# A change to a kernel

A Trainium2 kernel in raw Bass. Each change is traced through the code before it is run; then its result is given, and at the end why.

## The inputs

From the reference program:

~~~python
D_MODEL = 1024
BATCH = 1
SEQ = 256
DEPTH = 1
CHUNK = 64
PLE_DIM = 256
BRANCH_WIDTH = D_MODEL // 2
N_BRANCH = 4
SG_BLOCK = 128
SG_GROUPS = 4
SG_WIDTH = BRANCH_WIDTH
GLA_HEADS = 4
GLA_DK = 64
GLA_DV = BRANCH_WIDTH // GLA_HEADS
GLA_RANK = 16
GLA_TAU = 16.0
ATT_HEADS = 8
ATT_HD = BRANCH_WIDTH // ATT_HEADS
ATT_BAND = 9
MAX_REL = 256
REL_TABLE = CHUNK + MAX_REL
CONV_WIDTH = BRANCH_WIDTH
CONV_K = 31
D_FF = 4 * D_MODEL
EPS = 1e-6
NEG_INF = -1e30
IN_SPLITS = (SG_WIDTH, SG_WIDTH,
             GLA_HEADS * GLA_DK, GLA_HEADS * GLA_DK, GLA_HEADS * GLA_DV, GLA_HEADS * GLA_DV, GLA_RANK,
             ATT_HEADS * ATT_HD, ATT_HEADS * ATT_HD, ATT_HEADS * ATT_HD,
             CONV_WIDTH, CONV_WIDTH)
IN_COLS = 2 * SG_WIDTH + 2 * GLA_HEADS * GLA_DK + 2 * GLA_HEADS * GLA_DV + GLA_RANK + 3 * ATT_HEADS * ATT_HD + 2 * CONV_WIDTH
M_HEADS = 4
M_HEAD_DIM = 128
M_WIDTH = M_HEADS * M_HEAD_DIM
M_CONV = 4
M_CHUNK = 64
A_HEADS = 8
A_HEAD_DIM = 64
N_MOD = 6
def setup_inputs(seed=0):
    out = dict(first_inputs(seed))
    for name, value in second_inputs(seed + 1).items():
        if name != "x":
            out[name + "_2"] = value
    return out
def setup_inputs(seed=0):
    import zlib
    import numpy as np
    out = dict(_drawn_inputs(seed))
    spreads = {}
    factors = {'sg_ln_g': 4.262,
     'sg_ln_b': 8.0,
     'gla_b_a': 4.42,
     'gla_norm_g': 3.788,
     'conv_dw_b': 4.11,
     'conv_ln_g': 3.356,
     'conv_ln_b': 8.0,
     'b_gate': 8.0,
     'norm3_g': 8.0,
     'b_ple_gate': 8.0,
     'ada_b_2': 2.75,
     'norm1_g_2': 8.0,
     'norm2_g_2': 8.0,
     'normf_g_2': 26.611,
     'conv_b_2': 175.21,
     'm_norm_g_2': 31.552}
    for name, (base, spread) in spreads.items():
        noise = np.random.default_rng([zlib.crc32(name.encode()), seed]).standard_normal(out[name].shape)
        drawn = base * np.exp(spread * noise) if base else spread * noise
        out[name] = jnp.asarray(drawn.astype(out[name].dtype))
    for name, factor in factors.items():
        out[name] = (out[name] * factor).astype(out[name].dtype)
    return out
~~~

## The kernel

This version passes the check below. Parts that the changes do not touch are left out, as marked.

~~~python
from contextlib import ExitStack
import numpy as np
import concourse.bass as bass
from concourse import mybir
F32 = mybir.dt.float32
F32R = mybir.dt.float32r
I32 = mybir.dt.int32
ALU = mybir.AluOpType
ACT = mybir.ActivationFunctionType
AXX = mybir.AxisListType.X
D = 1024
T = 256
KD = 8
SLAB = 8
# ... lines 15 to 59 left out
    f("w_down_2", (0,), 0, 8, NF2)
    return p
NAMES = (["v", "gv", "gk", "cg", "ca", "ga", "u", "gq", "gr", "aq", "ak", "av",
# ... lines 63 to 69 stand in the diff
def main_banks():
    out, n = {}, 0
    for name, (kind, w, lead, c0, m, K) in zip(NAMES, plan()):
# ... lines 73 to 88 left out
    off, at = {}, 0
# ... lines 90 to 119 left out
def slab_ends():
    out, u = {}, 0
    for name, (kind, w, lead, c0, m, K) in zip(NAMES, plan()):
# ... lines 123 to 128 left out
            u += m // 128 * K
            if u % SLAB == 0:
                out[name, 0] = out[name, 1] = u // SLAB - 1
# ... lines 132 to 138 stand in the diff
    "sg": ([14, 14], [8, 11, 12, 15, 16, 22, 24, 25, 26], [9, 23, 24]),
    "gla": ([19, 26, 28, 30, 32, 33, 34, 39], [20, 22, 24, 27, 29, 31, 36, 38, 41, 43],
            [20, 21, 22, 26, 33, 34, 37, 39, 42]),
# ... lines 142 to 144 left out
    "conv": ([73, 78], [*(n for n in range(18, 70) if n not in (36, 41, 63, 64)), 72, 75, 76, 79, 80, 81, 82, 83],
             [73, 75, 78, 79, 80, 81, 82]),
    "trig": ([], [98, 100, 102, 104, 106, 108], [104, 110]),
# ... lines 148 to 167 stand in the diff
}
WARM = 10
TAPS = [3] * 13 + [4] * 2 + [5] * 3 + [3, 2] + [1] * 10 + [2] * 7 + [3] * 11
class Signal:
    def __init__(self, h):
        self.h, self.n, self.value, self.fixed = h, 0, {}, False
    def up(self, *name, by=1):
        self.n += by
        for each in (name if isinstance(name[0], tuple) else (name,)):
            self.value[each] = self.n
        return self.h, by
    def at(self, *name):
        return self.h, self.value[name] if self.fixed else 0
# ... lines 181 to 185 left out
    def wait_ge(self, h, value):
        if self.seen.get(h.name, 0) < value:
            self.seen[h.name] = value
            self.engine.wait_ge(h, value)
# ... lines 190 to 194 left out
def build(nc, A, out):
# ... lines 196 to 199 left out
    EVENTS, ENDS = events(), slab_ends()
    steps = [{}, {}, {}]
    for name, after in STEPS.items():
        for of, each in zip(steps, after if isinstance(after, tuple) else (after,) * 3):
# ... lines 204 to 211 left out
    with ctx:
        def sb(name, shape, dt=F32, c=ctx):
            return c.enter_context(nc.sbuf_tensor(name, shape, dt))
        every = []
        def signals(names):
            of = [Signal(ctx.enter_context(nc.semaphore(name))) for name in names.split()]
# ... lines 218 to 227 left out
        H = sb("H", [128, KD, T])
# ... lines 229 to 236 left out
        nrm = sb("nrm", [128, 5 * T])
        acc, aw, std = nrm[:, 0:T], nrm[:, T:2 * T], nrm[:, 2 * T:3 * T]
        rbc, rbc2 = nrm[:, 3 * T:4 * T], nrm[:, 4 * T:5 * T]
        hv = [t512[i][:, j * T:(j + 1) * T] for i in range(2) for j in range(2)]
        banks = [ctx.enter_context(nc.psum_tensor(f"bank{i}", [128, 512], F32)) for i in range(8)]
# ... lines 242 to 248 left out
        merged = s1("merged", [128, 8, T])
# ... lines 250 to 254 left out
        Zhi, Zlo = (Yhi[1], Yhi[2]), (Ylo[1], Ylo[2])
# ... lines 256 to 283 left out
        ple = s2("ple", [128, 8, T])
# ... lines 285 to 300 left out
        mpad = s3("mpad", [128, 8, 3 + T])
# ... lines 302 to 307 left out
        a8 = s3("a8", [128, 8, T])
# ... lines 309 to 327 left out
        a8r = (a8r0, a8r1)
# ... lines 329 to 337 left out
        def col(name, i=0, p=slice(0, 128)):
            return cols[p, COFF[name] + i:COFF[name] + i + 1]
# ... lines 340 to 344 left out
        half = lambda j: slice(j * T, (j + 1) * T)
# ... lines 346 to 353 left out
        hi, lo_v, mm, drained_s, drained_v = signals("hi lo_v mm drained_s drained_v")
        sq, added, summed, root, rstd = signals("sq added summed root rstd")
# ... lines 356 to 363 left out
        emb_s, emb_v, emb_m = signals("emb_s emb_v emb_m")
# ... lines 365 to 369 left out
        gate_s, merge_v, merge_s = signals("gate_s merge_v merge_s")
        res_v, trig_v, trig_s = signals("res_v trig_v trig_s")
        ada_v, ada_s, ada_pe, red_v, mod_v, mod_s = signals("ada_v ada_s ada_pe red_v mod_v mod_s")
        r2_v, aw_v, aw_pe, aw_s, rb_v = signals("r2_v aw_v aw_pe aw_s rb_v")
        shift_s, shift_v, mqk_v, mqk_s = signals("shift_s shift_v mqk_v mqk_s")
        fin_v, fin_s, ifg_v, ifg_s, ifg_pe = signals("fin_v fin_s ifg_v ifg_s ifg_pe")
        ml_v, ml_s, ml_pe, rope_v = signals("ml_v ml_s ml_pe rope_v")
        turn_in = signals("turn0 turn1")
# ... lines 378 to 383 left out
        main = {of: banks[n] for of, n in main_banks().items()}
        def drained(name, p):
            return (drained_s if drained_s.has(name, p) else drained_v).at(name, p)
        def sync_program(sp):
            w = Waiting(sp)
            def load_slab(s):
# ... lines 390 to 392 left out
                sp.dma_start(raw[:, s % NRAW, :], A["stream"][s]).then_inc(*raw_in[s % NRAW].up(s, by=16))
            def fetch(n):
                if n < 48:
                    if n >= 3:
                        w.wait_ge(*ada_v.at(n - 3))
                    else:
                        w.wait_ge(*gla_s.at("hi", 3))
                        w.wait_ge(*gla_v.at("lo", 3))
                        w.wait_ge(*gla_pe.at("o", 1))
                    sp.dma_start(araw[:, n % 3, :], A["ada"][n % 8, :, (n // 8) * 1024:(n // 8) * 1024 + 1024]
                                 ).then_inc(*ar_in[n % 3].up(n, by=16))
            def ada():
                fetch(0)
                fetch(1)
                for n in range(48):
# ... lines 408 to 421 stand in the diff
                load_slab(s)
            sp.dma_start(cols[:, 8:NCOL], A["cols"][:, 8:NCOL]).then_inc(*cols_in.up("in", by=16))
            load_slab(4)
            load_slab(5)
            sp.dma_start(mats[:, :], A["mats"]).then_inc(*mats_in.up("in", by=16))
            load_slab(6)
            for name in NAMES:
                if name == "gq":
                    sp.dma_start(TB[:, :, :], A["TB"]).then_inc(*tb_in.up("in", by=16))
                if name == "ff1":
                    w.wait_ge(*mm.at("wo", 3))
                    sp.dma_start(posi, A["pos"]).then_inc(*pos_in.up("in", by=16))
                    sp.dma_start(pT, A["pT"]).then_inc(*pT_in.up("in", by=16))
                if name == "mq0":
                    w.wait_ge(*mm.at("pg", 3))
# ... lines 437 to 455 left out
        def tensor_program(pe):
# ... lines 457 to 548 left out
            def att():
# ... lines 550 to 565 left out
                for hp in range(4):
                    for hf in range(2):
                        b, sp = banks[6 + hf], pbuf[hf][0]
# ... lines 569 to 665 left out
            def att2():
# ... lines 667 to 679 left out
                for hp in range(4):
                    for hf in range(2):
                        b, sp = banks[5 + hf], pbuf2[hf][0]
# ... lines 683 to 707 left out
            tasks = {"r1": r1(), "r4": r4(), "conv": conv(), "sg": sg(), "gla": gla(), "att": att(), "sums": sums(), "r2": r2(),
                     "A": normed(), "ifg": ifg_task(), "mlstm": mlstm(), "att2": att2()}
            def ready(name, k):
# ... lines 711 to 714 left out
                if name == "br0":
                    w.wait_ge(*sg_s.at("hi", k // 2))
                    w.wait_ge(*sg_v.at("lo", k // 2))
                    return Yhi[0][:, k, :], Ylo[0][:, k, :]
                if name == "br1":
                    w.wait_ge(*gla_s.at("hi", k))
                    w.wait_ge(*gla_v.at("lo", k))
                    return Yhi[2][:, k, :], Ylo[2][:, k, :]
                if name == "br3":
                    w.wait_ge(*conv_s.at("hi", k))
                    w.wait_ge(*conv_v.at("lo", k))
                    return Yhi[0][:, k, :], Ylo[0][:, k, :]
                if name == "br2":
                    w.wait_ge(*att_s.at("hi", k))
# ... lines 729 to 736 stand in the diff
                    w.wait_ge(*ga_s.at(of, k))
                    w.wait_ge(*ga_v.at(of, k))
                    return Ahi[:, k, :], Alo[:, k, :]
# ... lines 740 to 742 left out
                    return Fhi[:, k, :], Flo[:, k, :]
                if name == "ple":
# ... lines 745 to 751 stand in the diff
                    w.wait_ge(*shift_v.at("pg", T + 1))
                    return hib[:, k, :], lob[:, k, :]
                if name == "pa":
                    w.wait_ge(*att2_s.at("hi", k))
                    w.wait_ge(*att2_v.at("lo", k))
                    return Yahi[:, k, :], Yalo[:, k, :]
                if name == "pm":
                    w.wait_ge(*ml_s.at("hi", k))
                    w.wait_ge(*ml_v.at("lo", k))
                    return Ymhi[:, k, :], Ymlo[:, k, :]
                if name == "wo2":
                    w.wait_ge(*merge2_s.at(k // 2))
                    w.wait_ge(*merge2_v.at("lo", k // 2))
                    return Mhi[:, k, :], Mlo[:, k, :]
                if name in ("zg0", "zu0"):
                    w.wait_ge(*ah_s.at("wo2", k))
                    w.wait_ge(*ah_v.at("wo2", k))
                    w.wait_ge(*shift_s.at("wo2", T + 1))
                    w.wait_ge(*shift_v.at("wo2", T + 1))
# ... lines 771 to 773 left out
                    w.wait_ge(*xu_v.at(k // 2))
                    return Uhi[:, k, :], Ulo[:, k, :]
# ... lines 776 to 782 stand in the diff
                    w.wait_ge(*xa_s.at(k))
                    w.wait_ge(*xa_v.at(k))
                return Ahi[:, k, :], Alo[:, k, :]
            u, held = 0, []
            def bank(name, p):
                if (name, p) in ASIDE:
                    return banks[ASIDE[name, p]]
                if len(held) >= 3:
                    w.wait_ge(*drained(*held[-3]))
# ... lines 792 to 806 left out
            def first_product(name):
                nonlocal u
                _, _, _, _, m, K = PLAN[name]
                bs = [bank(name, tt) for tt in range(2)]
                ts = [slice(tt * 128, (tt + 1) * 128) for tt in range(2)]
                for k in range(K):
# ... lines 813 to 825 left out
                    for tt in range(2):
                        i = pe.matmul(bs[tt][:, 0:m], xh[:, ts[tt]], wl, start=False, stop=k == K - 1)
                        of = [(name, tt)] * (k == K - 1) + [("slab", u // SLAB - 1)] * (tt == 1 and u % SLAB == 0)
# ... lines 829 to 836 left out
            for name in NAMES[1:]:
                kind, _, _, _, m, K = PLAN[name]
                if kind == "T":
                    bs = [bank(name, tt) for tt in range(2)]
                    for k in range(K):
                        xh, xl = ready(name, k)
                        wh, wl = weights(m // 128)
                        for tt in range(2):
                            o, ts, last = bs[tt][:, 0:m], slice(tt * 128, (tt + 1) * 128), k == K - 1
# ... lines 846 to 848 left out
                            of = [(name, tt)] * last + [("slab", u // SLAB - 1)] * (tt == 1 and u % SLAB == 0)
                            if of:
                                i.then_inc(*mm.up(*of))
# ... lines 852 to 854 left out
                wide = name in WIDE
                for p in range(-(-m // 2)):
# ... lines 857 to 865 stand in the diff
                        os = [b[:, half(j)] for j in range(2)]
                    for k in range(K):
                        xh, xl = ready(name, k)
                        for j in range(nt):
# ... lines 870 to 876 left out
                            of = [(name, p)] * last + [("slab", u // SLAB - 1)] * (u % SLAB == 0)
                            if of:
                                i.then_inc(*mm.up(*of))
# ... lines 880 to 896 left out
        def vector_program(v):
# ... lines 898 to 1001 left out
            def sg():
# ... lines 1003 to 1019 left out
                for gp in range(2):
                    w.wait_ge(*sg_pe.at(gp))
                    for n in range(2):
                        bv = banks[(4, 7)[gp]][:, :].rearrange("p (g n i) -> p g n i", g=2, n=2)[:, :, n, :]
                        ov = o[gp].rearrange("p (g n i) -> p g n i", g=2, n=2)[:, :, n, :]
                        bias = bc1[:, 1280 + gp * 256:1280 + gp * 256 + 256].rearrange("p (g i) -> p g i", g=2)
                        v.tensor_tensor(ov, bv, bias, ALU.add).then_inc(*sg_v.up("add", gp, n))
# ... lines 1027 to 1233 left out
            def xb():
# ... lines 1235 to 1240 left out
            def normed():
                w.wait_ge(*sq.at("A", 1))
                v.tensor_tensor(t512[0][:, :], t512[0][:, :], t512[1][:, :], ALU.add).then_inc(*added.up("A", 1))
                yield
                for p in (2, 3):
                    w.wait_ge(*added.at("A", p - 1))
                    w.wait_ge(*sq.at("A", p))
                    v.tensor_tensor(t512[0][:, :], t512[0][:, :], t512[1][:, :], ALU.add).then_inc(*added.up("A", p))
# ... lines 1249 to 1251 left out
            def final():
                w.wait_ge(*rstd.at("A"))
                for k in range(8):
                    v.scalar_tensor_tensor(out=H[:, k, :], in0=H[:, k, :], scalar=col("fg", k), in1=rbc,
                                           op0=ALU.mult, op1=ALU.mult).then_inc(*res_v.up("fin", k))
                    if k % 2:
                        yield
            def emb():
                for p in range(4):
                    ahead("pg", p, lambda k: modg[:, k:k + 1], hib, lob)
                    weighted(p)
# ... lines 1263 to 1270 stand in the diff
                            y, o = mpad[:, ct, c:c + T], mqk[:, ct, :]
                            if c == 0:
                                v.tensor_scalar(o, y, col("c2w", 4 * ct), col("c2b", ct), ALU.mult, ALU.add
                                                ).then_inc(*mqk_v.up(p, c, j))
                            else:
                                w.wait_ge(*mqk_v.at(p, c - 1, j))
                                v.scalar_tensor_tensor(out=o, in0=y, scalar=col("c2w", 4 * ct + c), in1=o,
# ... lines 1278 to 1298 left out
            def mlstm():
# ... lines 1300 to 1312 left out
                for hp in range(2):
# ... lines 1314 to 1388 left out
                    for i in HF:
                        h = 2 * hp + i
                        w.wait_ge(*ml_s.at("hi", h))
                        v.tensor_tensor(Ymlo[:, h, :], hsc[:, i, 1, :], Ymhi[:, h, :].bitcast(F32), ALU.subtract
# ... lines 1393 to 1402 stand in the diff
                    for j in range(2):
                        i = v.tensor_tensor(a8[:, 2 * p + j, :], a8[:, 2 * p + j, :], cosT[:, :], ALU.mult)
                    i.then_inc(*rope_v.up("c", p))
                    w.wait_ge(*rope_v.at("c", p))
# ... lines 1407 to 1415 stand in the diff
                     "r2": r2(), "xb": xb(), "A": normed(), "emb": emb(), "final": final(), "mconv": mconv(), "ifg": ifg_task(), "mlstm": mlstm(),
                     "rope": rope(), "att2": att2(), "x4": x4()}
            def scaled_low(k, g, hi_, lo_, tile=None):
                return v.scalar_tensor_tensor(out=lo_[:, k, 0:T], in0=H[:, k if tile is None else tile, :], scalar=g,
                                              in1=hi_[:, k, 0:T].bitcast(F32), op0=ALU.mult, op1=ALU.subtract)
            def gain(tag, p, of):
                w.wait_ge(*(drained_v if tag == "wo" else res_v).at(tag, p))
                for k in (2 * p, 2 * p + 1):
                    w.wait_ge(*ga_s.at(tag, k))
                    scaled_low(k, col(of, k), Ahi, Alo).then_inc(*ga_v.up((tag, k)))
            def ahead(tag, p, g, hi_, lo_):
                w.wait_ge(*(drained_v if tag == "wo2" else res_v).at(tag, p))
# ... lines 1428 to 1444 left out
            def gate_pair(name, p, b):
                g, mg = gates[:, 2 * p:2 * p + 2, :], merged[:, 2 * p:2 * p + 2, :]
                w.wait_ge(*gate_s.at(name[2], p // 2))
                if name == "br0":
# ... lines 1449 to 1474 stand in the diff
                for j in range(2):
                    v.tensor_tensor(sg_[:, 0, half(j)], bs[j][:, 0:T], rbc, ALU.mult)
                for j in range(2):
                    i = v.tensor_copy(shb[:, j:j + 1], bs[j][:, T:T + 1])
                i.then_inc(*drained_v.up(("zg0", 0)))
            def fin_zu():
                fin_zg()
                w.wait_ge(*mm.at("zu0", 0))
                w.wait_ge(*x4_v.at(7))
                bs, t = [main["zu0", 0], banks[5]], t512[1]
                for j in range(2):
                    v.tensor_tensor(t[:, half(j)], bs[j][:, 0:T], rbc, ALU.mult)
                for j in range(2):
                    i = v.tensor_copy(shb[:, 2 + j:3 + j], bs[j][:, T:T + 1])
                i.then_inc(*drained_v.up(("zu0", 0)))
# ... lines 1490 to 1503 left out
            def after_pair(name, p, b):
# ... lines 1505 to 1521 left out
                elif name == "ff1":
                    for q in ((p - 1, p) if p == 15 else (p - 1,)):
                        if q >= 0:
                            w.wait_ge(*xf_s.at(q))
                            v.tensor_tensor(flat(Flo, q), t512[1 - q % 2][:, :], flat(Fhi, q).bitcast(F32),
                                            ALU.subtract).then_inc(*xf_v.up(q))
                elif name == "ff2":
                    w.wait_ge(*mm.at(name, p))
                    w.wait_ge(*r2_v.at("sq"))
                    for j in range(2):
                        i = v.tensor_tensor(ftmp[:, half(j)], b[:, half(j)], rbc2, ALU.mult)
                    i.then_inc(*drained_v.up((name, p)))
                    w.wait_ge(*drained_v.at(name, p))
                    v.tensor_tensor(H[:, pair, :], H[:, pair, :], ftmp[:, :].rearrange("p (j t) -> p j t", j=2), ALU.add
                                    ).then_inc(*res_v.up(name, p))
                    gain("ff2", p, "n3g")
                    add_squares("r3", p, t512[0])
                elif name == "pg":
                    t = araw[:, p % 3, 0:512]
# ... lines 1541 to 1556 stand in the diff
                elif name == "mv":
                    w.wait_ge(*mm.at(name, p))
                    w.wait_ge(*bc2_in.at("in"))
                    v.tensor_tensor(mv[:, p, :], b[:, :], bc2[:, :], ALU.add).then_inc(*drained_v.up((name, p)))
                elif name == "pm":
                    w.wait_ge(*mm.at(name, p))
                    w.wait_ge(*gab_s.at(p // 2))
                    v.tensor_tensor(mg2[:, pair, :], pairv(b), gab[:, pair, :], ALU.mult
                                    ).then_inc(*drained_v.up((name, p)))
                elif name == "pa":
                    g, mg = gab[:, 8 + 2 * p:10 + 2 * p, :], mg2[:, pair, :]
                    w.wait_ge(*mm.at(name, p))
                    w.wait_ge(*gab_s.at(2 + p // 2))
                    v.tensor_tensor(g, pairv(b), g, ALU.mult).then_inc(*drained_v.up((name, p)))
                    w.wait_ge(*drained_v.at(name, p))
                    v.tensor_tensor(mg, mg, g, ALU.add).then_inc(*merge2_v.up(p))
# ... lines 1573 to 1604 left out
                    v.tensor_tensor(Blo[:, :, :], pT, Bhi[:, :, :].bitcast(F32), ALU.subtract).then_inc(*emb_v.up("lo"))
# ... lines 1606 to 1623 left out
            for q in range(2):
                first_low(q)
                c = slice(q * 512, q * 512 + 512)
                w.wait_ge(*hi.at("half", q))
                v.tensor_tensor(wlo[:, 0, c], raw[:, 0, c], whi[:, 0, c].bitcast(F32), ALU.subtract
                                ).then_inc(*lo_v.up(("half", q), (q - 1,)))
# ... lines 1630 to 1636 left out
            v.tensor_tensor(scr[:, 0:512], scr[:, 0:512], scr[:, 512:1024], ALU.add).then_inc(*added.up("r1", 2))
            w.wait_ge(*added.at("r1", 2))
            v.tensor_tensor(t512[0][:, :], t512[0][:, :], scr[:, 0:512], ALU.add).then_inc(*added.up("r1", 3))
# ... lines 1640 to 1646 stand in the diff
                    if n == int(n) and n >= 1:
                        low_part(int(n) + 3)
                    for task in v_steps.get(n, ()):
                        if task in tasks:
                            next(tasks[task], None)
                after(name)
        def scalar_program(a):
            w = Waiting(a)
            highs = set()
            def high_part(s):
# ... lines 1657 to 1660 left out
                if s >= NHL:
                    w.wait_ge(*mm.at("slab", s - NHL))
# ... lines 1663 to 1758 left out
            def exps(hp, buf, st, v_, s_):
                for hf in range(2):
                    w.wait_ge(*v_.at("n", hp, hf))
                    for j, x, y in TT:
                        i = a.activation(buf[hf][0][:, x:y], buf[hf][0][:, x:y], ACT.Exp,
                                         bias=st[:, 8 * hf + 2 + j:8 * hf + 3 + j],
# ... lines 1765 to 1817 left out
            def xb():
# ... lines 1819 to 1821 left out
            def emb():
# ... lines 1823 to 1832 left out
            def normed():
                w.wait_ge(*xb_v.at(7))
                square("A", 0, t512[0][:, :])
                square("A", 1, t512[1][:, :])
                yield
                for p in (2, 3):
                    w.wait_ge(*added.at("A", p - 1))
                    square("A", p, t512[1][:, :])
                    yield
                w.wait_ge(*rb_v.at("rb"))
# ... lines 1843 to 1849 stand in the diff
                    yield
            def ifg_task():
# ... lines 1852 to 1857 left out
                a.activation(lf[:, :, :], lf[:, :, :], ACT.Ln, bias=1.0).then_inc(*ifg_s.up("ln"))
                yield
            def mlstm():
                for hp in range(2):
# ... lines 1862 to 1870 left out
                    for i in range(2):
                        w.wait_ge(*ml_pe.at("t", hp, i))
                        a.activation(Wt[:, i, :], banks[3 + i][:, 0:384], ACT.Copy).then_inc(*ml_s.up("p", hp, i))
                    yield
                    for i in range(2):
                        w.wait_ge(*ml_pe.at("h", hp, i))
                        a.activation(hsc[:, i, 0, :], banks[3 + i][:, 0:T], ACT.Square).then_inc(*ml_s.up("q", hp, i))
                    yield
                    for i in range(2):
                        w.wait_ge(*ml_pe.at("n", hp, i))
                        a.activation(hsc[:, i, 0, :], banks[3 + i][:, 0:T], ACT.Sqrt, scale=1.0 / 128, bias=col("eps")
                                     ).then_inc(*ml_s.up("root", hp, i))
                    yield
                    for i in range(2):
                        h = 2 * hp + i
                        w.wait_ge(*ml_v.at("y", h))
# ... lines 1887 to 1899 stand in the diff
                    g = sg_[:, 0, half(j)]
                    i = a.activation(g, g, ACT.Silu, bias=shb[:, j:j + 1])
# ... lines 1902 to 1904 left out
                a.activation(flat(Uhi, 0), sg_[:, 0, :], ACT.Copy).then_inc(*xu_s.up(0))
                yield
            tasks = {"mfin": mfin(), "zfin": zfin(), "r1": r1(), "xa": xa(), "conv": conv(), "sg": sg(), "gla": gla(), "att": att(), "trig": trig(), "ada": ada(),
                     "r2": r2(), "xb": xb(), "A": normed(), "emb": emb(), "mconv": mconv(), "ifg": ifg_task(), "mlstm": mlstm(),
                     "att2": att2(), "x4": x4()}
            def gain(tag, p, of):
                w.wait_ge(*(drained_v if tag == "wo" else res_v).at(tag, p))
# ... lines 1912 to 1920 stand in the diff
                    a.activation(hi_[:, :, c], src, ACT.Copy).then_inc(*shift_s.up(tag, c))
            def biased(name, p, b, dst, bias):
                w.wait_ge(*mm.at(name, p))
                for j in range(2):
                    i = a.activation(dst[:, 2 * p + j, :], b[:, half(j)], ACT.Identity, bias=col(bias[0], bias[1] + j))
                i.then_inc(*drained_s.up((name, p)))
            def copied(name, p, b, dst, f, **kw):
                w.wait_ge(*mm.at(name, p))
                a.activation(dst, b, f, **kw).then_inc(*drained_s.up((name, p)))
            def rows(name, p, dst, f):
                w.wait_ge(*rstd.at("r1c"))
                w.wait_ge(*mm.at(name, p))
                a.activation(dst, main[name, p][:, 0:PLAN[name][4]], f, scale=stat[:, 10 + p:11 + p]
                             ).then_inc(*drained_s.up((name, p)))
            def after_pair(name, p, b):
# ... lines 1936 to 1948 left out
                elif name == "aq":
                    copied(name, p, b[:, :], aq[:, pair, :], ACT.Copy, scale=0.125)
                elif name == "ak":
                    copied(name, p, b[:, :], ak[:, pair, :], ACT.Copy)
                elif name == "av":
                    copied(name, p, b[:, :], av[:, p, :], ACT.Copy)
                elif name[:2] == "gt":
                    if name != "gt0":
                        before = NAMES[NAMES.index(name) - 1]
                        w.wait_ge(*(drained_v.at("br0", p) if before == "br0" else merge_v.at(before, p)))
# ... lines 1959 to 1964 stand in the diff
                    gain("wo", p, "n2g")
                    if p:
                        w.wait_ge(*added.at("r2", p - 1))
                    square("r2", p, t512[0][:, :])
                elif name == "ff1":
# ... lines 1970 to 1975 left out
                    w.wait_ge(*drained_s.at(name, p))
                    a.activation(t[:, :], t[:, :], ACT.Square).then_inc(*xf_s.up("sq", p))
                    w.wait_ge(*xf_s.at("sq", p))
                    a.activation(flat(Fhi, p), t[:, :], ACT.Copy).then_inc(*xf_s.up(p))
# ... lines 1980 to 1984 left out
                elif name == "ple":
                    w.wait_ge(*emb_v.at("lo"))
# ... lines 1987 to 1996 stand in the diff
                        a.activation(spare, ones[:, 0:1], ACT.Sqrt)
                elif (name, p) == ("mq0", 0):
                    w.wait_ge(*rstd.at("r3"))
# ... lines 2000 to 2011 stand in the diff
                    biased(name, p, b, a8, ("baqk", 2 * p))
                elif name == "av2":
                    copied(name, p, b[:, :], av2[:, p, :], ACT.Copy)
# ... lines 2015 to 2018 left out
                elif name == "pa":
                    w.wait_ge(*merge2_v.at(p))
                    a.activation(Mhi[:, pair, :], mg2[:, pair, :], ACT.Copy).then_inc(*merge2_s.up(p))
                elif name == "wo2":
# ... lines 2023 to 2142 left out
def _arrays(x):
# ... lines 2144 to 2196 left out
    half = 32
# ... lines 2198 to 2237 left out
def kernel(**inputs):
# ... lines 2239 to 2242 left out
    A = {n: nc.dram_tensor("in_" + n, a.shape, mybir.dt.from_np(a.dtype), kind="ExternalInput").ap()
# ... lines 2244 to 2249 left out
~~~

## The check

Each version is built for the chip and then run in the instruction-level simulator with its race detector on. The run must end, and the outputs must be finite and agree with the reference within bounds. A version can fail by a data race, a semaphore race, a deadlock, NaN or inf, wrong values, a read of memory that it has not written, or a refusal by the build. The simulator fills memory that was never written with NaN and refuses most reads of bytes that still belong to an earlier tile.

## Change 1, to the kernel above

~~~diff
--- before.py
+++ after.py
@@ -63,7 +63,7 @@
           "gt0", "br0", "gt1", "br1", "gt2", "br2", "gt3", "br3", "wo", "ff1", "ff2", "ple", "pg",
           "mq0", "mq1", "mif", "mv", "aqk", "av2", "mo", "gab", "pm", "pa", "wo2"]
          + [f"{a}{j}" for j in range(NF2 // 2) for a in ("zg", "zu")] + ["dn"])
-WIDE = ("mq0", "zg0", "zu0")
+WIDE = ("mq0", "mq1", "zg0", "zu0")
 UNNORMED = ("v", "gv", "gk")
 AFTER_VECTOR = ("br3", "wo", "ff2", "pa", "wo2", "dn") + tuple(f"zu{j}" for j in range(1, NF2 // 2))
 ASIDE = {("gv", 1): 4}
@@ -132,7 +132,8 @@
     return out
 ADA = [66, 68, 70, 72, 74, 77, 79, 81] + [97 + i * 13 // 10 for i in range(40)]
 SUMS = [ADA[8 * b + 7] + 2 for b in range(6)]
-TURNS = [186, 188, 190, 192]
+TURNS = [186, 190, 192, 193]
+ROPE = (0, 2, 1, 3)
 STEPS = {
     "r1": ([3], [4], [3, 5]),
     "xa": ([], [5, 6, 7, 8, 9], [5, 6, 7, 8]),
@@ -148,20 +149,20 @@
     "ada": ([], ADA, [58]),
     "sums": (SUMS, [n + 1 for n in SUMS] + [SUMS[5] + 3], []),
     "r2": ([98], [96, 100, 101], [98]),
-    "xb": ([], [173, 173, 174, 174, 174], [173, 173, 174, 174]),
+    "xb": ([], [173, 174, 175, 176, 177], [173, 174, 175, 176]),
     "emb": ([], [165, 167, 169], [165, 167, 169]),
-    "A": ([183], [177, 178, 181, 186], [175, 178, 180, 184]),
+    "A": ([185], [180, 181, 183, 187], [179, 180, 182, 186]),
     "final": ([], [202, 206, 210, 214], []),
     "ifg": ([180, 186], [181, 185, 187], [182, 183]),
-    "rope": ([], [189, 191, 192, 195], []),
+    "rope": ([], [189, 192, 195, 197], []),
     "mlstm": ([191, 193, 195, 197, 199, 203, 206, 208, 209, 211],
               [188, 192, 194, 198, 201, 202, 204, 204, 207, 210, 213, 213, 214],
               [192, 195, 197, 199, 202, 206, 208, 209, 211, 213]),
     "att2": ([193, 198, 199, 200, 204, 205, 206, 210, 211, 212, 216, 218],
              [194, 196, 200, 201, 202, 206, 207, 208, 212, 213, 214, 219],
              [194, 198, 200, 200, 204, 206, 206, 210, 212, 212, 216, 218]),
-    "mfin": ([], [175], [175]),
-    "mconv": ([], [*range(177, 189)], [180, 183, 186, 189]),
+    "mfin": ([], [173, 175, 177, 179], [174, 176, 178, 180]),
+    "mconv": ([], [*range(179, 188), 188, 188, 189], [182, 185, 188, 190]),
     "r4": ([232.5], [], []),
     "x4": ([], [234, 235, 235, 235, 235], [234, 235, 235, 235]),
     "zfin": ([], [236, 237, 238], [236, 237]),
@@ -408,14 +409,14 @@
                     fetch(n + 2)
                     yield
             def rope():
-                for p in range(4):
+                for n, p in enumerate(ROPE):
                     w.wait_ge(*drained("aqk", p))
-                    if p >= 2:
-                        w.wait_ge(*rope_v.at("done", p - 2))
+                    if n >= 2:
+                        w.wait_ge(*rope_v.at("done", ROPE[n - 2]))
                     for q in range(4):
                         to, of = slice(32 * q, 32 * q + 32), slice(32 * (q ^ 1), 32 * (q ^ 1) + 32)
-                        sp.dma_start(a8r[p % 2][to, :, :], a8[of, 2 * p:2 * p + 2, :]
-                                     ).then_inc(*turn_in[p % 2].up(p, by=16))
+                        sp.dma_start(a8r[n % 2][to, :, :], a8[of, 2 * p:2 * p + 2, :]
+                                     ).then_inc(*turn_in[n % 2].up(p, by=16))
                     yield
             tasks = {"ada": ada(), "rope": rope()}
             for s in range(4):
@@ -729,8 +730,9 @@
                     w.wait_ge(*att_v.at("lo", k))
                     return Yhi[1][:, k, :], Ylo[1][:, k, :]
                 if name == "wo":
-                    w.wait_ge(*merge_s.at(k // 2))
-                    w.wait_ge(*merge_v.at("lo", k // 2))
+                    of = (3, k - 6) if k >= 6 else (k // 2,)
+                    w.wait_ge(*merge_s.at(*of))
+                    w.wait_ge(*merge_v.at("lo", *of))
                     return Zhi[k // 4][:, k % 4, :], Zlo[k // 4][:, k % 4, :]
                 if name in ("ff1", "pg"):
                     of = {"ff1": "wo", "pg": "ff2"}[name]
@@ -745,7 +747,7 @@
                     w.wait_ge(*emb_s.at("hi"))
                     w.wait_ge(*emb_v.at("lo"))
                     return Bhi[:, k, :], Blo[:, k, :]
-                if name == "mq0":
+                if name in ("mq0", "mq1"):
                     w.wait_ge(*ah_s.at("pg", k))
                     w.wait_ge(*ah_v.at("pg", k))
                     w.wait_ge(*shift_s.at("pg", T + 1))
@@ -776,7 +778,7 @@
                 if name[0] == "z":
                     w.wait_ge(*x4_s.at(k))
                     w.wait_ge(*x4_v.at(k))
-                elif NAMES.index(name) > NAMES.index("mq0"):
+                elif NAMES.index(name) > NAMES.index("mq1"):
                     w.wait_ge(*xb_s.at(k))
                     w.wait_ge(*xb_v.at(k))
                 else:
@@ -857,9 +859,10 @@
                     nt = min(2, m - 2 * p)
                     b = bank(name, p)
                     if wide:
-                        second = 5 if (name, p) in (("mq0", 1), ("zu0", 0)) else 4
+                        second = 5 if (name, p) in (("mq0", 1), ("mq1", 1), ("zu0", 0)) else 4
                         os = [b[:, 0:T + 2], banks[second][:, 0:T + 2]]
-                        w.wait_ge(*(red_v.at(5) if name == "mq0" else ml_s.at("root", 1, 1)))
+                        w.wait_ge(*(red_v.at(5) if name == "mq0" else drained_v.at("mq0", p) if name == "mq1"
+                                    else ml_s.at("root", 1, 1)))
                         if name == "zu0":
                             w.wait_ge(*att2_s.at("p", 3, 0))
                     else:
@@ -1263,8 +1266,8 @@
                     yield
             def mconv():
                 w.wait_ge(*mpad_g.at("set"))
-                for p in range(4):
-                    w.wait_ge(*(fin_s.at(p) if p < 2 else drained("mq1", p - 2)))
+                for p in (0, 2, 1, 3):
+                    w.wait_ge(*fin_s.at(p))
                     for c in range(4):
                         for j in range(2):
                             ct = 2 * p + j
@@ -1393,10 +1396,10 @@
                                         ).then_inc(*ml_v.up("lo", h))
                     yield
             def rope():
-                for p in range(4):
-                    a, r = a8[:, 2 * p:2 * p + 2, :], a8r[p % 2]
+                for n, p in enumerate(ROPE):
+                    a, r = a8[:, 2 * p:2 * p + 2, :], a8r[n % 2]
                     w.wait_ge(*trig_s.at("cos"))
-                    w.wait_ge(*turn_in[p % 2].at(p))
+                    w.wait_ge(*turn_in[n % 2].at(p))
                     for j in range(2):
                         i = v.tensor_tensor(r[:, j, :], r[:, j, :], sinT[:, :], ALU.mult)
                     i.then_inc(*rope_v.up("m", p))
@@ -1407,9 +1410,9 @@
                     v.tensor_tensor(a, a, r[:, :, :], ALU.add).then_inc(*rope_v.up("done", p))
                     yield
             def mfin():
-                fin_b(0)
-                fin_b(1)
-                yield
+                for p in range(4):
+                    fin_b(p)
+                    yield
             def zfin():
                 yield from fin_zu()
             tasks = {"mfin": mfin(), "zfin": zfin(), "r1": r1(), "xa": xa(), "conv": conv(), "sg": sg(), "gla": gla(), "att": att(), "trig": trig(), "ada": ada(), "sums": sums(),
@@ -1449,26 +1452,37 @@
                     v.tensor_tensor(mg, pairv(b), g, ALU.mult).then_inc(*drained_v.up((name, p)))
                     return
                 v.tensor_tensor(g, pairv(b), g, ALU.mult).then_inc(*drained_v.up((name, p)))
+                if (name, p) == ("br3", 3):
+                    low_z(2)
+                    w.wait_ge(*drained_v.at(name, p))
+                    for j in range(2):
+                        v.tensor_tensor(mg[:, j, :], mg[:, j, :], g[:, j, :], ALU.add).then_inc(*merge_v.up(name, p, j))
+                    for j in range(2):
+                        w.wait_ge(*merge_s.at(p, j))
+                        v.tensor_tensor(Zlo[1][:, 2 + j, :], merged[:, 6 + j, :], Zhi[1][:, 2 + j, :].bitcast(F32),
+                                        ALU.subtract).then_inc(*merge_v.up("lo", p, j))
+                    return
                 w.wait_ge(*drained_v.at(name, p))
                 v.tensor_tensor(mg, mg, g, ALU.add).then_inc(*merge_v.up(name, p))
-                if name == "br3":
-                    for q in ((p - 1, p) if p == 3 else (p - 1,)):
-                        if q >= 0:
-                            at = slice(2 * (q % 2), 2 * (q % 2) + 2)
-                            w.wait_ge(*merge_s.at(q))
-                            v.tensor_tensor(Zlo[q // 2][:, at, :], merged[:, 2 * q:2 * q + 2, :],
-                                            Zhi[q // 2][:, at, :].bitcast(F32), ALU.subtract
-                                            ).then_inc(*merge_v.up("lo", q))
+                if name == "br3" and p:
+                    low_z(p - 1)
+            def low_z(q):
+                at = slice(2 * (q % 2), 2 * (q % 2) + 2)
+                w.wait_ge(*merge_s.at(q))
+                v.tensor_tensor(Zlo[q // 2][:, at, :], merged[:, 2 * q:2 * q + 2, :],
+                                Zhi[q // 2][:, at, :].bitcast(F32), ALU.subtract).then_inc(*merge_v.up("lo", q))
             def fin_b(p):
-                w.wait_ge(*mm.at("mq0", p))
-                bs = [main["mq0", p], banks[4 + p]]
+                of = ("mq0", p) if p < 2 else ("mq1", p - 2)
+                w.wait_ge(*rb_v.at("rb"))
+                w.wait_ge(*mm.at(*of))
+                bs = [main[of], banks[4 + p % 2]]
                 for j in range(2):
                     v.tensor_tensor(mpad[:, 2 * p + j, 3:3 + T], bs[j][:, 0:T], rbc2, ALU.mult
                                     ).then_inc(*fin_v.up("m", p, j))
                 for j in range(2):
                     i = v.tensor_tensor(shb[:, 2 * p + j:2 * p + j + 1], bs[j][:, T:T + 1], col("bmqk", 2 * p + j),
                                         ALU.add)
-                i.then_inc(*drained_v.up(("mq0", p)))
+                i.then_inc(*drained_v.up(of))
             def fin_zg():
                 w.wait_ge(*mm.at("zg0", 0))
                 bs = [main["zg0", 0], banks[4]]
@@ -1541,16 +1555,25 @@
                     w.wait_ge(*mm.at(name, p))
                     w.wait_ge(*rstd.at("r3"))
                     for j in range(2):
-                        i = v.tensor_tensor(t[:, half(j)], b[:, half(j)], rbc, ALU.mult)
-                    i.then_inc(*drained_v.up((name, p)))
+                        v.tensor_tensor(t[:, half(j)], b[:, half(j)], rbc, ALU.mult
+                                        ).then_inc(*drained_v.up((name, p, j), (name, p)))
                     low_part(ENDS[name, p] + 3)
+                    if p == 3:
+                        for j in range(2):
+                            w.wait_ge(*emb_s.at("pg", p, j))
+                            v.tensor_tensor(ple[:, 6 + j, :], ple[:, 6 + j, :], t[:, half(j)], ALU.mult
+                                            ).then_inc(*emb_m.up(p, j))
+                        for j in range(2):
+                            w.wait_ge(*emb_m.at(p, j))
+                            v.tensor_tensor(H[:, 6 + j, :], H[:, 6 + j, :], ple[:, 6 + j, :], ALU.add
+                                            ).then_inc(*res_v.up((name, p, j), (name, p)))
+                        next(tasks["emb"])
+                        return
                     w.wait_ge(*emb_s.at("pg", p))
                     v.tensor_tensor(ple[:, pair, :], ple[:, pair, :], t.rearrange("p (j t) -> p j t", j=2), ALU.mult
                                     ).then_inc(*emb_m.up(p))
                     w.wait_ge(*emb_m.at(p))
                     v.tensor_tensor(H[:, pair, :], H[:, pair, :], ple[:, pair, :], ALU.add).then_inc(*res_v.up(name, p))
-                    if p == 3:
-                        next(tasks["emb"])
                 elif (name, p) == ("mq0", 0):
                     w.wait_ge(*aw_s.at("root"))
                     v.reciprocal(rbc2, std).then_inc(*rb_v.up("rb"))
@@ -1640,7 +1663,7 @@
             for name in NAMES:
                 for what, n in EVENTS[name]:
                     if what == "pair":
-                        if (name, n) in ENDS and ENDS[name, n] >= 1 and name != "pg":
+                        if (name, n) in ENDS and ENDS[name, n] >= 1 and name != "pg" and (name, n) != ("br3", 3):
                             low_part(ENDS[name, n] + 3)
                         after_pair(name, n, main[name, n])
                         continue
@@ -1843,7 +1866,7 @@
                 square_root("A", 7)
                 yield
             def mconv():
-                for p in range(4):
+                for p in (0, 2, 1, 3):
                     w.wait_ge(*mqk_v.at(p, 3, 1))
                     m = mqk[:, 2 * p:2 * p + 2, :]
                     a.activation(m, m, ACT.Silu).then_inc(*mqk_s.up(p))
@@ -1887,13 +1910,13 @@
                         a.activation(Ymhi[:, h, :], hsc[:, i, 1, :], ACT.Copy).then_inc(*ml_s.up("hi", h))
                     yield
             def mfin():
-                for p in range(2):
-                    w.wait_ge(*drained_v.at("mq0", p))
+                for p in range(4):
+                    w.wait_ge(*(drained_v.at("mq0", p) if p < 2 else drained_v.at("mq1", p - 2)))
                     for j in range(2):
                         m = mpad[:, 2 * p + j, 3:3 + T]
                         i = a.activation(m, m, ACT.Identity, bias=shb[:, 2 * p + j:2 * p + j + 1])
                     i.then_inc(*fin_s.up(p))
-                yield
+                    yield
             def zfin():
                 w.wait_ge(*drained_v.at("zg0", 0))
                 for j in range(2):
@@ -1912,9 +1935,12 @@
                 for k in (2 * p, 2 * p + 1):
                     a.activation(Ahi[:, k, :], H[:, k, :], ACT.Copy, scale=col(of, k)).then_inc(*ga_s.up((tag, k)))
             def ahead(tag, p, g, hi_):
-                w.wait_ge(*(drained_v if tag == "wo2" else res_v).at(tag, p))
                 w.wait_ge(*mod_v.at("gg"))
+                if (tag, p) != ("pg", 3):
+                    w.wait_ge(*(drained_v if tag == "wo2" else res_v).at(tag, p))
                 for k in (2 * p, 2 * p + 1):
+                    if (tag, p) == ("pg", 3):
+                        w.wait_ge(*res_v.at(tag, p, k - 6))
                     a.activation(hi_[:, k, 0:T], H[:, k, :], ACT.Copy, scale=g(k)).then_inc(*ah_s.up((tag, k)))
             def shift(tag, src, hi_):
                 for c in (T, T + 1):
@@ -1959,6 +1985,11 @@
                     biased(name, p, b, gates, ("bgate", 8 * int(name[2]) + 2 * p))
                 elif name == "br3":
                     q = slice(2 * (p % 2), 2 * (p % 2) + 2)
+                    if p == 3:
+                        for j in range(2):
+                            w.wait_ge(*merge_v.at(name, p, j))
+                            a.activation(Zhi[1][:, 2 + j, :], merged[:, 6 + j, :], ACT.Copy).then_inc(*merge_s.up(p, j))
+                        return
                     w.wait_ge(*merge_v.at(name, p))
                     a.activation(Zhi[p // 2][:, q, :], merged[:, pair, :], ACT.Copy).then_inc(*merge_s.up(p))
                 elif name == "wo":
@@ -1987,10 +2018,10 @@
                     copied(name, p, b[:, :], ple[:, pair, :], ACT.Copy)
                 elif name == "pg":
                     t = araw[:, p % 3, 0:512]
-                    w.wait_ge(*drained_v.at(name, p))
                     for j in range(2):
-                        i = a.activation(t[:, half(j)], t[:, half(j)], ACT.Sigmoid, bias=col("bple", 2 * p + j))
-                    i.then_inc(*emb_s.up("pg", p))
+                        w.wait_ge(*drained_v.at(name, p, j))
+                        a.activation(t[:, half(j)], t[:, half(j)], ACT.Sigmoid, bias=col("bple", 2 * p + j)
+                                     ).then_inc(*emb_s.up(("pg", p, j), ("pg", p)))
                     high_part(ENDS[name, p] + 4)
                     if p == 3:
                         next(tasks["emb"])
@@ -2000,12 +2031,6 @@
                     w.wait_ge(*aw_pe.at("aw"))
                     a.activation(std, banks[6][:, 0:T], ACT.Sqrt, scale=1.0 / D, bias=col("eps2")
                                  ).then_inc(*aw_s.up("root"))
-                elif name == "mq1":
-                    w.wait_ge(*mm.at(name, p))
-                    for j in range(2):
-                        k = 4 + 2 * p + j
-                        i = a.activation(mpad[:, k, 3:3 + T], b[:, half(j)], ACT.Identity, bias=col("bmqk", k))
-                    i.then_inc(*drained_s.up((name, p)))
                 elif name == "mif":
                     copied(name, p, b[:, 0:T], ifg[:, :], ACT.Identity, bias=col("bmi"))
                 elif name == "aqk":
~~~

### Trace

1. The diff, hunk by hunk.
 - `WIDE` gains `mq1`: T+2 column products and a second bank.
 - `TURNS`, `ROPE`: rope pairs run in order 0, 2, 1, 3 with later turns.
 - `STEPS`: xb, A, rope, mfin, mconv move.
 - sync rope: a8r and turn_in are indexed by turn n.
 - `ready`: `wo` waits per tile for k >= 6; `mq1` reads hib/lob; the xb branch starts after `mq1`.
 - PE wide: banks 4/5 for `mq1`, with a wait on `drained_v.at("mq0", p)`.
 - vector mconv, rope, mfin: new orders, four mfin steps.
 - gate_pair: `br3` pair 3 is split per tile; `low_z`.
 - `fin_b`: pairs 2 and 3, plus a wait on rb.
 - vector `pg`: per-half signals, pair 3 split.
 - low_part exclusion for (`br3`, 3).
 - scalar mconv, mfin, ahead, `br3`, `pg`; the old `mq1` branch is removed.

2. Slab numbers. The printed shapes give 8 units of 128x128 per slab, so `pg` takes 163-170, `mq0` 171-174, `mq1` 175-178, `mif` 179, `mv` 180-183 and `aqk` 184-191. The old emb steps at 165, 167, 169 and rope turn at 186 agree. The plan itself is left out, so this count is inferred.

3. Does `fin_b(0)` at vector step 173 wait on something the vector emits later? It waits `rb_v.at("rb")`, raised in the (`mq0`, 0) pair, which ends at slab 172. `mm.at("mq0", 0)` is posted there too. `fin_b(1)` at 175 needs slab 174, `fin_b(2)` at 177 needs 176, `fin_b(3)` at 179 needs 178. Each product is issued before its drain. PE pair (`mq1`, 0) waits for `fin_b(0)`, whose inputs are (`mq0`, 0) and the aw chain. The line that issues aw on PE is left out; the old vector blocked on that chain at the (`mq0`, 0) pair, so it already had to come early. No cycle is visible.

4. Banks 4 and 5. `mq0` p writes banks[4+p]. `mq1` p=0 takes second=4 after `drained_v.at("mq0", 0)`; p=1 takes 5 after `("mq0", 1)`. `fin_b` uses `banks[4 + p % 2]`: p=2 gives 4, p=3 gives 5, matching. Each bank holds one group of 258 fp32 columns, 1032 bytes of 2048, so no `first_mm` clears another open group.

5. Who writes banks 4 and 5 next? `fin_b(3)` reads bank 5 at vector step 179, while PE's ifg step is at 180. If ifg used bank 5, would it be ordered? `bank()` waits `drained(*held[-3])`. With mq0-1, mq1-0, mq1-1 held, `mif` waits mq0-1. `mv` is stored one bank per token half, and a `T` product takes both banks at its start: the waits are for mq1-0 and mq1-1. PE step 180 falls after them. mlstm's bank 4 follows too. The removed scalar branch means `drained` no longer finds `mq1` in `drained_s` and picks `drained_v`, raised by `drained_v.up(of)`. The name is a tuple inside a tuple, so `up` stores ("mq1", 0).

6. hib/lob now live until slab 178. Could a later writer land on them? Vector mconv first runs at 179, and mfin precedes it in `STEPS`, so `fin_b(3)`, with `mm.at("mq1", 1)`, comes before mqk is written. The scalar's `mif` copy waits a later mm. xb writes Ahi/Alo during 173-177, as it did while `mq0` read hib. mpad tiles 4 and 5 are now written at 177, before (`mq1`, 1) has finished with hib; where mpad lies relative to hib is left out.

7. Operands of the new pairs. `col("bmqk", 2*p+j)` reaches 7, as the removed branch did. mpad has 8 tiles. `shb[:, 2*p+j]` reaches column 7, where printed old uses stop at 3. The declaration of shb is left out, so its width is not decidable here. Each `tensor_tensor` has one PSUM input, one SBUF input (rbc2 or the bmqk column) and an SBUF output, which is legal. `fin_b` reads rbc2 after a semaphore wait, which the Trainium skill's VectorE page demands for a same-engine read-after-write.

8. Values: `mq1` now multiplies H times the gain by the same weights, scales by rbc2, then adds the shift column product plus bmqk in the Identity bias. That is `mq0`'s formula, and fp32 mpad keeps the accuracy.

9. mfin and mconv. Scalar mfin at 174, 176, 178, 180 trails vector 173, 175, 177, 179 by one. Vector mconv has 9+3 = 12 steps, three per pair: pair 0 at 179-181, pair 2 at 182-184, pair 1 at 185-187, pair 3 at 188, 188, 189. Scalar takes 182, 185, 188, 190, each after its pair. fin_s rises in order 0..3, so waits 1, 3, 2, 4 are all sound. mqk_s now rises 0, 2, 1, 3; a named wait for pair 2 still implies pair 0. PE's own wait is left out.

10. A and xb. xb ends at 177 on the vector and scalar A starts at 179. The chain is s179, v180, s180, v181, s182, v183, PE185, s186, v187: each after the first waits on an earlier element. `mif` at 179 needs xb complete by 177, which holds.

11. Rope. Turn n=0 (p=0) is at sync 186 after aqk-0 ends at 185; n=1 (p=2) at 190 after 189. n=2 (p=1, a8r[0]) at 192 waits done(0), vector 189. n=3 (p=3, a8r[1]) at 193 waits done(2), vector 192. Vector takes them at 189, 192, 195, 197, after each turn. turn_in[0] goes 64 for p=0, then 128 for p=1, issued only after done(0); no other increments can meet the wait. Sync issues slabs well ahead (seven before the loop), so blocking there starves nobody. att2's first step at 193 needs q and k tiles from pairs 0 and 2, done at vector 192.

12. `br3` pair 3. Vector adds tile j and raises `("br3", 3, j)`; scalar waits it, writes Zhi and raises merge_s (3, j); vector waits, writes Zlo and raises ("lo", 3, j). Both adds precede any wait on merge_s, so no mutual wait. `low_z(2)` waits merge_s 2, raised at scalar's previous pair. PE uses (3, 0) for k=6 and (3, 1) for k=7, both keys created.
 Is low slab 91 lost by the exclusion? br3-3 ends at 88, and the step branch calls `low_part(int(n) + 3)` at 88. Steps such as 174 and 189 are pair ends that old tasks used, so those step events exist. PE needs only 89 and 90 meanwhile, made earlier.

13. `pg`. The half signals are raised with `((name, p, j), (name, p))`, and the second overwrites the pair key, so pair waiters get the full count. Scalar reads half 0 while vector writes half 1: disjoint bytes. For p=3, ple tile, then `emb_m.at(p, j)`, then H, each with a wait; scalar `ahead` waits `res_v.at("pg", 3, k - 6)` for k=6, 7. Vector's `next(tasks["emb"])` precedes its return, so ah_v for k=6, 7 is still produced.

14. Weighing. No fault follows from the printed lines. The riskiest new access is PE reusing banks 4/5 for `mq1` and later tasks; `drained_v.at("mq0", p)` closes the first, `held[-3]` at `mv` the second. The remaining doubt is hidden: shb's width and the layout of hib, mpad and a8r. The forecast is a pass.

Verdict before the run: it passes the check (chance of passing: 79 in 100).

### Result

The version passed the check.

## Why change 1 passed

A near version failed with a data race:

~~~text
RaceCondition: Single-core race (core 0)
READ(nrm) without proper synchronization with prior op WRITE(nrm) which is DVE instruction #674, but this READ is only synchronized with DVE instructions through #671.
Prior Instruction I-10845 : DVE Reciprocal wait:S[aw_s]>=1 out=[dt.float32@nrm_set+1024:[[1280, 128], [1, 256]]] in=[dt.float32@nrm_set+512:[[1280, 128], [1, 256]]]  update:S[rb_v]++1
Current Instruction I-10849 : DVE TensorTensor out=[dt.float32@mpad_set+3:[[2072, 128], [1, 256]]] in=[dt.float32@bank1_set:[[512, 128], [1, 256]], dt.float32@nrm_set+1024:[[1280, 128], [1, 256]]] op=AluOpType.mult  update:S[fin_v]++1
~~~

From that version to this one (the hunks that bear on the fault; 7 others are left out):

~~~diff
--- before.py
+++ after.py
@@ -1473,4 +1474,5 @@
             def fin_b(p):
                 of = ("mq0", p) if p < 2 else ("mq1", p - 2)
+                w.wait_ge(*rb_v.at("rb"))
                 w.wait_ge(*mm.at(*of))
                 bs = [main[of], banks[4 + p % 2]]
~~~

The tightest place is the gap between `v.reciprocal(rbc2, std)` at the (`mq0`, 0) pair and `fin_b(0)`, now stepped at vector 173. Both run on the Vector engine, and `fin_b` multiplies bank data by `rbc2`. What keeps it right is a wait on `rb_v` ahead of that read, which `w.wait_ge(*rb_v.at("rb"))` at the top of `fin_b` asks for.

The near version lacks that line, and its message shows the two instructions close together, I-10845 and I-10849. Its message names the pair: Reciprocal #674 writes `nrm_set+1024`, which is `nrm[:, 4 * T:5 * T]` = `rbc2`, and raises `rb_v`. The TensorTensor writing `mpad_set+3`, tile 0 of pair 0, reads it while synchronized only through #671. Waiting on `mm` orders the matmul, not this write.

The rule is in the message and on the Trainium skill's VectorE page: program order and the DRAIN do not make a same-engine read-after-write safe.

In the kernel before the change mfin stood at 175, after the xb steps at 173 and 174, and `fin_b` had no rb wait either. A wait inside xb or another task emitted in between likely covered it; those lines are left out. The near version also differs in 7 hunks that are not shown; the two instructions in the message are accounted for by the missing wait on `rb`.

On a chip. No chip run of this version is shown, and a pass in the simulator leaves that open.

The trace in hindsight. Step 7 decided it: it names `rbc2` read after a semaphore wait and the same-engine read-after-write rule; step 3 places the `rb` signal at the (`mq0`, 0) pair before step 173. One sentence of step 12 is false as written: `low_z(2)` waits on `merge_s.at(2)` before the two adds, so only the waits on `merge_s.at(p, j)` come after both adds. Its conclusion holds, because the scalar engine raises `merge_s` 2 at its previous pair without needing those adds. Steps 2, 6, 7, 9, 11 and 12 rest partly on left-out lines: the plan, the layout of hib and mpad, the width of shb, the yields of mconv, what att2 waits on, and the events that make low slab 91. The pass settles, for the simulator, the width of shb, the overlap doubt and the supply of slab 91.

To carry over. When a step is moved next to the Vector instruction that makes its operand, look for a wait that covers that producer, or an explicit drain; a wait on a matmul that has no wait for that producer ahead of it, direct or through another engine, or queue order on the same engine, does not cover it.
